# A change to a kernel

A Trainium2 kernel in Tile for eight cores. Each change is traced through the code before it is run; then its result is given, and at the end why.

## The inputs

From the reference program:

~~~python
D_MODEL = 1024
BATCH = 1
SEQ = 1024
DEPTH = 1
GDN_HEADS = 8
GDN_DK = 128
GDN_DV = 128
SSD_HEADS = 16
SSD_HEADDIM = 64
SSD_GROUPS = 2
SSD_STATE = 128
CONV_K = 4
CHUNK = 64
D_FF = 2816
FFN_CONV_K = 3
EPS = 1e-6
GDN_QK = GDN_HEADS * GDN_DK
GDN_V = GDN_HEADS * GDN_DV
SSD_D = SSD_HEADS * SSD_HEADDIM
SSD_BC = SSD_GROUPS * SSD_STATE
SSD_HPG = SSD_HEADS // SSD_GROUPS
MIX_WIDTH = GDN_V + SSD_D
GDN_CONV_CH = 2 * GDN_QK + GDN_V
SSD_CONV_CH = SSD_D + 2 * SSD_BC
IN_SPLITS = (GDN_QK, GDN_QK, GDN_V, GDN_V, GDN_HEADS, GDN_HEADS,
             SSD_D, SSD_D, SSD_BC, SSD_BC, SSD_HEADS)
D_IN_PROJ = sum(IN_SPLITS)
kernel_name = "hybrid_gdn_ssd_parallel_heads_convffn"
_drawn_inputs = setup_float32
def setup_float32(seed: int = 0) -> dict:
    key = jax.random.key(0)
    ks = jax.random.split(key, 24)
    f32 = jnp.float32
    L = DEPTH
    def nrm(k, shape, scale):
        return jax.random.normal(k, shape, f32) * scale
    def gain(k, shape):
        return 1.0 + 0.05 * jax.random.normal(k, shape, f32)
    def dt_bias(k, shape):
        dt = jnp.exp(jax.random.uniform(k, shape, f32, math.log(1e-3), math.log(1e-1)))
        return dt + jnp.log(-jnp.expm1(-dt))
    def a_log(k, shape):
        return jnp.log(jax.random.uniform(k, shape, f32, 1.0, 16.0))
    return {
        "x": nrm(ks[0], (BATCH, SEQ, D_MODEL), 1.0),
        "pre_mix_norm": gain(ks[1], (L, D_MODEL)),
        "w_in": nrm(ks[2], (L, D_MODEL, D_IN_PROJ), D_MODEL ** -0.5),
        "gdn_conv_w": nrm(ks[3], (L, CONV_K, GDN_CONV_CH), CONV_K ** -0.5),
        "gdn_a_log": a_log(ks[4], (L, GDN_HEADS)),
        "gdn_dt_bias": dt_bias(ks[5], (L, GDN_HEADS)),
        "gdn_norm_w": gain(ks[6], (L, GDN_DV)),
        "ssd_conv_w": nrm(ks[7], (L, CONV_K, SSD_CONV_CH), CONV_K ** -0.5),
        "ssd_conv_b": nrm(ks[8], (L, SSD_CONV_CH), 0.02),
        "ssd_a_log": a_log(ks[9], (L, SSD_HEADS)),
        "ssd_dt_bias": dt_bias(ks[10], (L, SSD_HEADS)),
        "ssd_d": gain(ks[11], (L, SSD_HEADS)),
        "ssd_norm_w": gain(ks[12], (L, SSD_D)),
        "w_out": nrm(ks[13], (L, MIX_WIDTH, D_MODEL), MIX_WIDTH ** -0.5),
        "post_mix_norm": gain(ks[14], (L, D_MODEL)),
        "pre_ffn_norm": gain(ks[15], (L, D_MODEL)),
        "w_up": nrm(ks[16], (L, D_MODEL, 2 * D_FF), D_MODEL ** -0.5),
        "ffn_conv_w": nrm(ks[17], (L, FFN_CONV_K, 2 * D_FF), FFN_CONV_K ** -0.5),
        "ffn_conv_b": nrm(ks[18], (L, 2 * D_FF), 0.02),
        "w_down": nrm(ks[19], (L, D_FF, D_MODEL), D_FF ** -0.5),
        "post_ffn_norm": gain(ks[20], (L, D_MODEL)),
    }
def setup_float32(seed=0):
    import zlib
    import numpy as np
    out = dict(_drawn_inputs(seed))
    spreads = {}
    factors = {'ssd_conv_b': 2.911, 'ffn_conv_b': 3.447}
    for name, (base, spread) in spreads.items():
        noise = np.random.default_rng([zlib.crc32(name.encode()), seed]).standard_normal(out[name].shape)
        drawn = base * np.exp(spread * noise) if base else spread * noise
        out[name] = __import__('jax').numpy.asarray(drawn.astype(out[name].dtype))
    for name, factor in factors.items():
        out[name] = (out[name] * factor).astype(out[name].dtype)
    return out
def setup_inputs():
    return {k: jnp.asarray(v).astype(jnp.bfloat16) for k, v in setup_float32(0).items()}
~~~

## The kernel

This version passes the check below. Parts that the changes do not touch are left out, as marked.

~~~python
import numpy as np
import ml_dtypes
import concourse.bass as bass
from concourse import mybir
from concourse.libnrt import PhysicalAddress, get_dma_mask_from_physical, logical_to_physical_core_id
BF = mybir.dt.bfloat16
F32 = mybir.dt.float32
ACT = mybir.ActivationFunctionType
ALU = mybir.AluOpType
GROUPS = [list(range(8))]
T = 1024
D = 1024
NCH = 8
P = 128
NB = 22
W = 130
EPS = 1e-6
LAT = 0.16
class Sched:
    def __init__(self, nbanks):
        self.free = {}
        self.ev = {}
        self.aset = None
        self.bank_free = [0.0] * nbanks
        self.use = {}
        self.cap = {}
        self.owner = {}
    def done(self, name, t):
        self.ev[name] = t
    def put(self, i, t):
        self.use[self.owner[i]] -= 1
        self.bank_free[i] = t
    def run(self, gens):
        st = [[g, next(g)] for g in gens]
        while st:
            moved = True
            while moved:
                moved = False
                for e in list(st):
                    r = e[1]
                    if r[0] == "wait" and all(n in self.ev for n in r[1]):
                        moved |= self._send(st, e, max(self.ev[n] for n in r[1]))
                    elif r[0] == "bank":
# ... lines 44 to 80 left out
    def _send(self, st, e, v):
        try:
            e[1] = e[0].send(v)
        except StopIteration:
            st[:] = [o for o in st if o is not e]
        return True
def input_shard_spec():
    return {"x": (None, ("core_a", "core_b", "hbm"), None)}
def _consts():
    i = np.arange(128)
    ident = np.eye(128)
# ... lines 92 to 104 left out
    ones = np.ones((128, 128))
# ... lines 106 to 110 left out
    flag[::4, 1] = 0.0
    return cb, cf, flag.astype(ml_dtypes.bfloat16)
def kernel(tc, ins, outs):
    nc = tc.nc
    V, S, PE, G, SP = nc.vector, nc.scalar, nc.tensor, nc.gpsimd, nc.sync
# ... lines 116 to 122 left out
    er_d = [nc.dram_tensor(f"decay_rows{j}", [16, 128], BF) for j in range(2)]
    def bc(ap, n):
        return ap.unsqueeze(len(ap.shape)).to_broadcast(list(ap.shape) + [n])
    with tc.sbuf_pool(name="outer", bufs=1) as po:
        xw = po.tile([P, D], BF, name="xw", tag="xw")
        SP.dma_start(out=xw[:], in_=x[:, :])
        pid = SP.partition_id()
        jpe = PE.partition_id() % 4
        grp = pid // 4
        CB = po.tile([P, cb_np.shape[1]], BF, name="CB")
        CF = po.tile([P, cf_np.shape[1]], F32, name="CF")
        ident, ones = CB[:, 0:128], CB[:, 128:256]
        m_strict, m_incl = CB[:, 256:384], CB[:, 384:512]
        sel = CB[:, 512:528]
        lev = [CB[:, 528 + 128 * l:656 + 128 * l] for l in range(7)]
        identf, onesf, triu = CF[:, 0:128], CF[:, 128:256], CF[:, 256:384]
        w_out_t = po.tile([P, 16, D], BF, name="w_out_t")
        xT = po.tile([P, 8, W], BF, name="xT")
        vec = po.tile([P, 256], F32, name="vec")
        sndg = po.tile([P, 8, W], BF, name="sndg", tag="sndg")
        snds = po.tile([P, 8, W], BF, name="snds", tag="snds")
        flag = po.tile([P, 2], F32, name="flag")
        rcvg = po.tile([P, 8, W], BF, name="rcvg", tag="rcvg")
        rcvs = po.tile([P, 8, W], BF, name="rcvs", tag="rcvs")
        HB = 528
        hTt = po.tile([P, 8 * 512 + 8 * HB], BF, name="hT", tag="hT")
        hTa = hTt[:, 0:4096].rearrange("p (r f) -> p r f", r=8)
        hTb = hTt[:, 4096:4096 + 8 * HB].rearrange("p (r f) -> p r f", r=8)
        def hs_(k, c0, n=1):
            v = hTa if k < 4 else hTb
            v = v[:, c0:c0 + n, (k % 4) * 128:(k % 4) * 128 + 128]
            return v if n > 1 else v[:, 0, :]
        def load_wu(dst, g):
            wu = ins["w_up"][0].rearrange("(k p) c -> p k c", p=P)
            for h in range(2):
                SP.dma_start(out=dst[:, :, 2 * h:2 * h + 2, :].rearrange("p k b c -> p k (b c)"),
                             in_=wu[:, :, h * 2816 + g * 256:h * 2816 + (g + 1) * 256])
        with tc.sbuf_pool(name="ph1", bufs=1) as p1, tc.psum_pool(name="ps1", bufs=1) as pp:
            bcAll = p1.tile([P, 8, 512], BF, name="bcAll")
            with tc.collective(replica_groups=GROUPS, shared_outs=[hTa, hTb, bcAll[:], rcvg[:], rcvs[:]], sems=5) as cc:
                def mk(i, dt=F32, n=512):
                    return pp.tile([P, n], dt, name="bank", tag=f"bk{i}")
# ... lines 165 to 167 left out
                def t1(shape, name, dt=F32):
                    return p1.tile(shape, dt, name=name)
                win = po.tile([P, 8, 1032], BF, name="win", tag="win")
# ... lines 171 to 174 left out
                sndh = p1.tile([P, 512 + HB], BF, name="sndh", tag="sndh")
                gate0 = t1([P, 2], "gate0", BF)
                xh = t1([P, 16], "xh", BF)
                LSET = "natural_log_exp_and_others"
# ... lines 179 to 186 left out
                def ldw(n):
                    SP.dma_start(out=win[:, :, off[n]:off[n] + 128], in_=w_in_r[:, :, bass.ds(cols[n], 128)])
# ... lines 189 to 195 left out
                def start():
                    wz = p1.tile([P, 512], BF, name="wz", tag="oz0")
                    G.memset(wz[:], 0.0)
                    jt = p1.tile([P, D], BF, name="junk", tag="junk")
                    warm = mk(7)
                    def heat(n):
                        for _ in range(n):
                            PE.matmul(warm[:], wz[:, 0:128], wz[:], start=True, stop=True)
# ... lines 204 to 227 left out
                    cc.remote_dma_broadcast_einops(hTb, sndh[:, 512:1040], remote_sem=cc.sems[1], repeat="R p f -> S p R f")
                    cc.wait_inc(cc.sems[0], 16, acquire=[hTa])
                    cc.wait_inc(cc.sems[1], 16, acquire=[hTb])
                    sc.done("hA", 10.0)
                    sc.done("hB", 13.2)
# ... lines 233 to 283 left out
                def cpy(eng, out, in_):
                    if eng == "ACT":
                        S.copy(out, in_)
                    else:
                        V.tensor_copy(out, in_)
                def copy_cost(n, deps):
                    return ("ANY", [("ACT", 0.06 + n * 0.000833), ("DVE", 0.07 + n * 0.00104)], deps)
# ... lines 291 to 318 left out
                def s_bc():
                    i, t = yield ("bank", "ms")
                    b = mk(i)
                    t = yield ("PE", 0.1, [t, 22.0])
                    PE.matmul(b[:, 0:10], ones[0:1, :], srow[0:1, 0:10], start=True, stop=True)
                    t = yield ("DVE", 0.1, [t])
                    V.tensor_copy(scf[:, 0:6], b[:, 0:6])
                    V.tensor_copy(scf[0:64, 6:7], b[0:64, 6:7])
                    V.tensor_copy(scf[64:128, 6:7], b[64:128, 7:8])
                    V.tensor_copy(flag[:], b[:, 8:10])
                    sc.put(i, t)
                    sc.done("bc", t)
                warr = {"k": 4, "q": 5.5, "v": 12, "B": 16, "C": 25.5, "x": 27, "za": 28.5, "zs": 30}
                def proj_mm(ps, n, hf, k0):
                    for k in (k0, k0 + 1):
                        PE.matmul(ps[:].rearrange("p (c f) -> p c f", f=P), win[:, k, off[n]:off[n] + 128], hs_(k, 4 * hf, 4), start=(k == 0), stop=(k == 7))
                def cin_for(n):
                    if n in zt_:
                        cin[n] = zt_[n]
                    elif n not in cin:
                        cin[n] = p1.tile([P, T + 4], BF, name="cin_" + n, tag=f"cin{order.index(n) % 3}")
                        G.memset(cin[n][:, 0:4], 0.0)
# ... lines 341 to 375 left out
                def s_conv(lst):
                    for n, hf in lst:
                        t = yield ("wait", [f"ci{n}{hf}", "dg" + n] + ([] if n in "kq" else ["EE0", "EE1"]))
                        i, tb = yield ("bank", "cv")
                        cp = mk(i)
# ... lines 381 to 393 left out
                def s_convV():
                    for hf in range(2):
                        t = yield ("wait", [f"civ{hf}", "vecA"])
                        cv = p1.tile([P, 512], F32, name="cv", tag="sndh")
# ... lines 398 to 413 left out
                def s_bcx():
# ... lines 415 to 447 left out
                    cc.remote_dma_broadcast_einops(bcAll[:], sndbc[:].rearrange("p j f -> p (j f)"), remote_sem=cc.sems[4], repeat="R p f -> S p R f")
                    cc.wait_inc(cc.sems[4], 16, acquire=[bcAll[:]])
                    for j, n in enumerate("BC"):
                        SP.dma_start(out=cout[n][:].rearrange("p (r f) -> p r f", r=4), in_=bcAll[:, bass.ds(grp * 4, 4), 256 * j:256 * j + 256])
# ... lines 452 to 456 left out
                def s_z():
                    t = yield ("wait", ["EE0", "EE1"])
                    for n, zt in (("za", zA), ("zs", zS)):
                        tz = yield ("wait", [f"ci{n}0", f"ci{n}1"])
                        t = yield ("ACT", 0.95, [t, tz], "S")
                        S.activation(zt[:], zt[:], ACT.Silu)
                    sc.done("z", t)
# ... lines 464 to 470 left out
                EXI = t1([P, 64], "EXI")
                RW = t1([P, 32], "RW")
                nb = t1([P, 8], "nb")
                t8, t9 = t1([P, 8], "t8"), t1([P, 8], "t9")
                EX = t1([P, 64], "EX")
# ... lines 476 to 478 left out
                RS, EXR = [], []
# ... lines 480 to 578 left out
                sqk = p1.tile([P, 2, T], BF, name="sqk", tag="sqYZ")
# ... lines 580 to 601 left out
                kb = p1.tile([P, 8, P], BF, name="kb", tag="xt0")
                vb = p1.tile([P, 8, P], BF, name="vb", tag="xt1")
                LT = p1.tile([P, 8, P], BF, name="LT", tag="xt2")
                qd = p1.tile([P, 8, P], BF, name="qd", tag="xt3")
                PK = t1([P, 8, 2, P], "PK", BF)
                YZ = p1.tile([P, 8, 2, P], BF, name="YZ", tag="sqYZ")
                QM = t1([P, 8, 2, P], "QM", BF)
                Sst = p1.tile([P, 8, P], BF, name="Sst", tag="xt5")
                def ch4(ap):
                    return ap.rearrange("p (c f) -> p c f", f=P)
# ... lines 612 to 653 left out
                XX = [None, None]
                def lv(t):
                    return t.unsqueeze(1).to_broadcast([P, 4, P])
                def s_G(g):
# ... lines 658 to 660 left out
                    for pr in range(2):
# ... lines 662 to 678 left out
                        EE = p1.tile([P, 2, 2, P], BF, name="EE", tag=f"EE{g}{pr}")
# ... lines 680 to 693 left out
                    cl = p1.tile([P, 6, 4, P], BF, name="cl", tag=f"cl{g}")
                    tc_ = {}
                    c1 = p1.tile([P, 4, P], BF, name="c1", tag=f"vv{g}", bufs=2)
                    t = yield ("DVE", 0.34, tl)
                    V.tensor_tensor(c1[:], LT[:, cs, :], lv(lev[0]), op=ALU.mult)
                    xxn = p1.tile([P, 4, 2, P], BF, name="xx0", tag=f"xx{g}", bufs=2)
# ... lines 700 to 716 left out
                    for l in range(1, 7):
# ... lines 718 to 726 left out
                        vv = p1.tile([P, 4, P], BF, name="vv", tag=f"vv{g}", bufs=2)
# ... lines 728 to 737 left out
                        xxn = p1.tile([P, 4, 2, P], BF, name="xxn", tag=f"xx{g}", bufs=2)
# ... lines 739 to 757 left out
                def s_W(g):
                    t0 = yield ("wait", [f"T{g}", f"prep{g}"])
                    for pr in range(2):
                        c0 = 4 * g + 2 * pr
# ... lines 762 to 800 left out
                def sil0():
                    return ["cov1", "cox1", "z"]
                def sil():
                    return [f"co{n}1" for n in "xBC"] + ["z"]
                def s_O(g):
# ... lines 806 to 815 left out
                    osq = p1.tile([P, 512], BF, name="osq", tag=f"osq{g}")
                    ts = yield ("ACT", 0.5, [t])
                    S.activation(osq[:], op_[:], ACT.Square)
                    oz = p1.tile([P, 512], BF, name="oz", tag=f"oz{g}")
# ... lines 820 to 827 left out
                    orl = p1.tile([P, 512], F32, name="orl", tag=("junk", "sndh")[g])
# ... lines 829 to 831 left out
                    orr = p1.tile([P, 512], BF, name="orr", tag=f"osq{g}")
# ... lines 833 to 838 left out
                xdd = p1.tile([P, 8, P], BF, name="xdd", tag="xt6")
                bt = p1.tile([P, 8, P], BF, name="bt", tag="xt4")
                cdec = t1([P, 2, T], "cdec", BF)
                Spad = t1([P, 8, 2, P], "Spad", BF)
                GT = t1([P, 8, 2, P], "GT", BF)
# ... lines 844 to 847 left out
                def s_S1(g):
                    cs = slice(4 * g, 4 * g + 4)
                    t0 = yield ("wait", [f"cox{g}", f"coB{g}", "xds"])
                    i, tb = yield ("bank", "ss")
                    tx = mk(i, BF)
# ... lines 853 to 898 left out
                def s_S2(g):
                    t0 = yield ("wait", [f"coC{g}", "row1"])
                    for h in range(2):
                        t = yield ("DVE", 0.34, [t0])
                        V.tensor_tensor(cdec[:, h, 512 * g:512 * g + 512], cdec[:, h, 512 * g:512 * g + 512], cout["C"][:, 512 * g:512 * g + 512], op=ALU.mult)
                    sc.done(f"cd{g}", t)
                def s_S3(g):
                    t0 = yield ("wait", ["cox1", "cov1", "coB0", "T0", "RS1", "xds"])
                    for pr in range(2):
                        c0 = 4 * g + 2 * pr
# ... lines 909 to 917 left out
                        EL = p1.tile([P, 2, 2, P], BF, name="EL", tag=f"EE{g}{pr}")
# ... lines 919 to 934 left out
                def s_Y(g):
# ... lines 936 to 947 left out
                    yt = p1.tile([P, 512], BF, name="yt", tag=f"yt{g}")
# ... lines 949 to 951 left out
                    t = yield ("DVE", 0.34, [t])
                    V.tensor_tensor(snds[:, 4 * g:4 * g + 4, 2:W], ch4(yt[:]), ch4(zS[:, 512 * g:512 * g + 512]), op=ALU.mult)
                    sc.done(f"Y{g}", t)
                def s_halo():
                    t = yield ("wait", ["O0", "O1"])
                    t = yield ("DVE", 0.1, [t])
                    V.tensor_copy(sndg[:, 1:8, 0:2], sndg[:, 0:7, W - 2:W])
                def s_halo2():
                    t = yield ("wait", ["Y0", "Y1"])
                    t = yield ("DVE", 0.1, [t])
                    V.tensor_copy(snds[:, 1:8, 0:2], snds[:, 0:7, W - 2:W])
                def s_fold():
                    yield ("wait", ["vecB", "T0"])
                    for k in range(8, 16):
                        yield ("G", 4.6, [35.0])
                        G.tensor_scalar(w_out_t[:, k, :], w_out_t[:, k, :], ssd_w[:, k - 8:k - 7], None, op0=ALU.mult)
                def s_misc():
                    tv = yield ("wait", ["vecB", "bc", "EE0", "EE1"])
                    t = yield ("DVE", 0.1, [tv])
                    V.tensor_scalar(xT[:, :, 0:2], xh[:].rearrange("p (k f) -> p k f", f=2), flag[:, 0:1], None, op0=ALU.mult)
                    i, tb = yield ("bank", "ms")
                    fps = mk(i, BF)
                    t = yield ("PE", 0.2, [tb])
                    PE.transpose(fps[:, 0:128], frow0[:], ident)
                    PE.transpose(fps[:, 128:176], frow1[:], ident[0:48, 0:48])
                    t = yield ("DVE", 0.3, [t])
                    V.tensor_copy(vec[:, 64:240], fps[:, 0:176])
                    sc.put(i, t)
                kq = [(n, hf) for n in "kq" for hf in range(2)]
                vx = [(n, hf) for n in "vx" for hf in range(2)]
                zz = [(n, hf) for n in ("za", "zs") for hf in range(2)]
                with tc.manual_schedule(engines={mybir.EngineType.PE, mybir.EngineType.Activation, mybir.EngineType.DVE, mybir.EngineType.Pool}):
                    sc.aset = "L"
                    sc.run([s_vec(), s_bc(), s_vec2(), s_conv(kq), s_norm(), s_scal(), s_bcx(), s_conv([("x", 0), ("x", 1)]), s_G(0), s_G(1), s_W(0), s_state(), s_W(1), s_prep(0), s_prep(1), s_prepv(0), s_prepv(1), s_convV(), s_O(0), s_O(1), s_halo(),
                            s_S1(0), s_S1(1), s_S2(0), s_S2(1), s_S3(0), s_S3(1), s_Y(0), s_Y(1), s_halo2()]
                           + [s_proj0(kq), s_sps(), s_proj(vx + zz), s_z(), s_misc(), s_fold()])
                wu_a = [po.tile([P, 2, 8, 4, P], BF, name=f"wu_a{j}", tag=t) for j, t in enumerate(("hT", "win"))]
                for g in range(4):
                    load_wu(wu_a[g // 2][:, g % 2], g)
                for snd, rcv, sm in ((sndg, rcvg, 2), (snds, rcvs, 3)):
                    cc.remote_dma_broadcast_einops(rcv[:], snd[:], remote_sem=cc.sems[sm], rearrange="R P S F -> S P R F")
                cc.wait_inc(cc.sems[2], 16, acquire=[rcvg[:]])
                cc.wait_inc(cc.sems[3], 16, acquire=[rcvs[:]])
        fw = [vec[:, 64 + 44 * k:108 + 44 * k] for k in range(3)]
        fb = vec[:, 196:240]
        with tc.sbuf_pool(name="ph2", bufs=1, reuse_waits="tile") as p2:
            gate = p2.tile([P, 2], BF, name="gate")
            SPM = {mybir.EngineType.SP}
            wu_b = p2.tile([P, 7, 8, 4, P], BF, name="wu_b")
            w_dn = p2.tile([P, NB, D], BF, name="w_dn")
            spm = tc.manual_schedule(engines=SPM)
            spm.__enter__()
            SP.dma_start(out=gate[:], in_=rcvs[:, 7, 0:2])
            for g in range(7):
                load_wu(wu_b[:, g], g + 4)
            wdr = ins["w_down"][0].rearrange("(k p) c -> p k c", p=P)
            for a, b in ((0, 6), (6, 12), (12, 17), (17, 22)):
                SP.dma_start(out=w_dn[:, a:b, :], in_=wdr[:, a:b, :])
            pfn = p2.tile([P, D], BF, name="pfn")
            SP.dma_start(out=pfn[:], in_=ins["post_ffn_norm"][0].partition_broadcast(P))
            spm.__exit__(None, None, None)
            MAN = {mybir.EngineType.PE, mybir.EngineType.Activation, mybir.EngineType.DVE}
            with tc.psum_pool(name="ps2", bufs=8) as pp, tc.manual_schedule(engines=MAN):
                def bank(dt=F32, n=512):
                    return pp.tile([P, n], dt, name="bank", tag="bank")
                sq = po.tile([P, 8, W], BF, name="sq", tag="sndg")
                mw = po.tile([P, 8, W], BF, name="mw", tag="snds")
                ms = po.tile([P, 8, W], BF, name="ms", tag="rcvs")
                V.tensor_tensor(sq[:], rcvs[:], rcvs[:], op=ALU.mult)
                gp = bank()
                mbs = [bank() for m in range(7)]
                def mix_g(m):
                    for r in range(8):
                        PE.matmul(mbs[m][:, 0:W], w_out_t[:, r, m * P:(m + 1) * P], rcvg[:, r, :], start=(r == 0), stop=False)
                def mix_s(m):
                    for r in range(8):
                        PE.matmul(mbs[m][:, 0:W], w_out_t[:, 8 + r, m * P:(m + 1) * P], ys[:, r, :], start=False, stop=(r == 7))
                    S.activation(ms[:, m, :], mbs[m][:, 0:W], ACT.Square)
                    V.tensor_scalar(mw[:, m, :], mbs[m][:, 0:W], post_w[:, m:m + 1], None, op0=ALU.mult)
                for m in range(4):
                    mix_g(m)
                for gq in range(2):
                    for r in range(4):
                        PE.matmul(gp[:, gq * W:(gq + 1) * W], ones, sq[:, 4 * gq + r, :], start=(r == 0), stop=(r == 3))
                gr = p2.tile([P, 2 * W], F32, name="gr")
                S.activation(gr[:], gp[:, 0:2 * W], ACT.Ln, scale=1.0 / 512, bias=EPS)
                grb = p2.tile([P, 2, W], BF, name="grb")
                S.activation(grb[:].rearrange("p g f -> p (g f)"), gr[:], ACT.Exp, scale=-0.5)
                ys = p2.tile([P, 8, W], BF, name="ys", tag="ys")
                for gq in range(2):
                    V.tensor_tensor(ys[:, 4 * gq:4 * gq + 4, :], rcvs[:, 4 * gq:4 * gq + 4, :], grb[:, gq, :].unsqueeze(1).to_broadcast([P, 4, W]), op=ALU.mult)
                for m in range(4, 7):
                    mix_g(m)
                mix_s(0)
                mbs.append(bank())
                mix_g(7)
                for m in range(1, 7):
                    mix_s(m)
                rp1 = bank()
                def acc1(m):
                    PE.matmul(rp1[:, 0:W], ones, ms[:, m, :], start=(m == 0), stop=(m == 7))
                mix_s(7)
                for m in range(8):
                    acc1(m)
                def fin_rms(rp, name):
                    rl = p2.tile([P, W], F32, name=name + "l")
                    S.activation(rl[:], rp[:, 0:W], ACT.Ln, scale=1.0 / D, bias=EPS)
                    rb = p2.tile([P, W], BF, name=name + "b")
                    S.activation(rb[:], rl[:], ACT.Exp, scale=-0.5)
                    return rb[:].unsqueeze(1).to_broadcast([P, 4, W])
                x1T = po.tile([P, 8, W], BF, name="x1T", tag="rcvg")
                h2T = p2.tile([P, 8, W], BF, name="h2T", tag="ys")
                rb = fin_rms(rp1, "r1")
                rp2 = bank()
                for q in range(2):
                    hs = slice(4 * q, 4 * q + 4)
                    V.tensor_tensor(mw[:, hs], mw[:, hs], rb, op=ALU.mult)
                    V.tensor_tensor(x1T[:, hs], mw[:, hs], xT[:, hs], op=ALU.add)
                    S.activation(sq[:, hs], x1T[:, hs], ACT.Square)
                    for m in range(4 * q, 4 * q + 4):
                        PE.matmul(rp2[:, 0:W], ones, sq[:, m, :], start=(m == 0), stop=(m == 7))
                x1w = po.tile([P, 8, W], BF, name="x1w", tag="snds")
                for m in range(8):
                    V.tensor_scalar(x1w[:, m, :], x1T[:, m, :], pff_w[:, m:m + 1], None, op0=ALU.mult)
                rb2 = fin_rms(rp2, "r2")
                for q in range(2):
                    hs = slice(4 * q, 4 * q + 4)
                    V.tensor_tensor(h2T[:, hs], x1w[:, hs], rb2, op=ALU.mult)
                x1 = po.tile([P, D], BF, name="x1", tag="xw")
                for q4 in range(2):
                    xp = bank(BF, 512)
                    for k in range(4):
                        PE.transpose(xp[:, k * P:(k + 1) * P], x1T[:, 4 * q4 + k, 2:W], ident)
                    V.tensor_copy(x1[:, 512 * q4:512 * q4 + 512], xp[:])
            with tc.psum_pool(name="ps3", bufs=1) as pp:
                fT = p2.tile([P, NB, P], BF, name="fT")
                dps = [pp.tile([P, 512], F32, name=f"dn{n}") for n in range(2)]
                pend = {}
                def up(b):
                    res = []
                    for h in range(2):
                        g, s = b // 2, 2 * h + b % 2
                        wt = wu_a[g // 2][:, g % 2] if g < 4 else wu_b[:, g - 4]
                        ps = pp.tile([P, W], F32, name="up", tag="up", bufs=5)
                        for k in range(8):
                            PE.matmul(ps[:], wt[:, k, s, :], h2T[:, k, :], start=(k == 0), stop=(k == 7))
                        cidx = h * 22 + b
                        t0 = p2.tile([P, P], F32, name="t0", tag=f"t0{h}", bufs=3)
                        S.activation(t0[:], ps[:, 2:W], ACT.Identity, scale=fw[2][:, cidx:cidx + 1], bias=fb[:, cidx:cidx + 1])
                        if h == 0 and b > 0:
                            up_silu(b - 1)
                        t1_ = p2.tile([P, P], F32, name="t1_", tag=f"t1{h}", bufs=3)
                        V.scalar_tensor_tensor(t1_[:], ps[:, 1:W - 1], fw[1][:, cidx:cidx + 1], t0[:], op0=ALU.mult, op1=ALU.add)
                        t2 = p2.tile([P, P], BF, name="t2", tag=f"t2{h}", bufs=4)
                        V.scalar_tensor_tensor(t2[:], ps[:, 0:W - 2], fw[0][:, cidx:cidx + 1], t1_[:], op0=ALU.mult, op1=ALU.add)
                        res.append(t2)
                    pend[b] = res
                def up_silu(b):
                    res = pend[b]
                    sg = p2.tile([P, P], BF, name="sg", tag="sg", bufs=4)
                    S.activation(sg[:], res[0][:], ACT.Silu)
                    eng = G if b < NB - 4 else V
                    eng.tensor_tensor(fT[:, b, :], sg[:], res[1][:], op=ALU.mult)
                def down(b, n):
                    if True:
                        PE.matmul(dps[n][:], fT[:, b, :], w_dn[:, b, 512 * n:512 * n + 512], start=(b == 0), stop=(b == NB - 1))
                LAG = 10
                fss = p2.tile([P, 2], F32, name="fss")
                frs = p2.tile([P, 2], F32, name="frs")
                fin = po.tile([P, 4, 256], BF, name="fin", tag="rcvs")
                tts = []
                with tc.manual_schedule(engines=MAN):
                    for b in range(NB):
                        up(b)
                        if b == NB - 1:
                            up_silu(b)
                            S.preload_act_table_set(LSET)
                        if b >= LAG:
                            for n in range(2):
                                down(b - LAG, n)
                    for n in range(2):
                        for b in range(NB - LAG, NB):
                            down(b, n)
                        jq = p2.tile([P, 512], BF, name="jq", tag="jq")
                        S.activation(jq[:], dps[n][:], ACT.Square, accum_out=fss[:, n:n + 1])
                        tt = p2.tile([P, 512], BF, name="tt", tag=f"tt{n}")
                        V.tensor_tensor(tt[:], dps[n][:], pfn[:, 512 * n:512 * n + 512], op=ALU.mult)
                        tts.append(tt)
                        if n == 0:
                            V.tensor_scalar(frs[:, 0:1], fss[:, 0:1], 1.0 / D, EPS, op0=ALU.mult, op1=ALU.add)
                    S.activation(frs[:, 1:2], fss[:, 1:2], ACT.Ln, scale=1.0 / D, bias=frs[:, 0:1])
                    S.activation(frs[:, 1:2], frs[:, 1:2], ACT.Exp, scale=-0.5)
                    for q in range(4):
                        V.scalar_tensor_tensor(fin[:, q, :], tts[q // 2][:, 256 * (q % 2):256 * (q % 2) + 256], frs[:, 1:2], x1[:, 256 * q:256 * q + 256], op0=ALU.mult, op1=ALU.add)
                evb = [po.tile([P, 2, 7, 256], BF, name=f"every{n}", tag=("hT", "win")[n]) for n in range(2)]
                evs = [evb[q // 2][:, q % 2] for q in range(4)]
                NQ = 4
                ov = out.rearrange("(r p) d -> p r d", p=P)
                with tc.collective(replica_groups=GROUPS, shared_outs=[e[:] for e in evb], sems=NQ) as cc:
                    for arm in tc.SwitchCoreId([mybir.EngineType.Pool, mybir.EngineType.SP], n=256):
                        r = arm.logical % 8
                        base = arm.logical - r
                        phys = [logical_to_physical_core_id(base + q, arm.node_id_4, trn_type="TRN2") for q in range(8)]
                        for n in range(NQ):
                            cs = slice(256 * n, 256 * n + 256)
                            if r != 0:
                                dst = PhysicalAddress.from_phys(phys[0])
                                cc.remote_dma(evs[n][:, r - 1, :], fin[:, n, :], remote_sem=cc.sems[n], pid=dst.pnc, routing_id=arm.pa.rid,
                                              dma_engine_mask=get_dma_mask_from_physical(phys[r], phys[0]))
                            else:
                                SP.dma_start(out=ov[:, 0, cs], in_=fin[:, n, :])
                        if r == 0:
                            cc.wait_entry_barrier(synchronizes=[])
                            inc = sum(bin(get_dma_mask_from_physical(phys[q], phys[0])).count("1") for q in range(1, 8))
                            for n in range(NQ):
                                cc.wait_inc(cc.sems[n], inc, acquire=[evs[n]])
                                SP.dma_start(out=ov[:, 1:8, 256 * n:256 * n + 256], in_=evs[n])
~~~

## The check

Each version is built for the chip and then run in the instruction-level simulator with its race detector on. The run must end, and the outputs must be finite and agree with the reference within bounds. A version can fail by a data race, a semaphore race, a deadlock, NaN or inf, wrong values, a read of memory that it has not written, or a refusal by the build. The simulator fills memory that was never written with NaN and refuses most reads of bytes that still belong to an earlier tile. Tile gives a tile its slot at its first write; tiles of one tag take their slots in the order in which the code first writes them, while other ready work may be reordered; a deadlock over slots is found when the kernel is built.

## Change 1, to the kernel above

~~~diff
--- before.py
+++ after.py
@@ -124,8 +124,9 @@
     def bc(ap, n):
         return ap.unsqueeze(len(ap.shape)).to_broadcast(list(ap.shape) + [n])
     with tc.sbuf_pool(name="outer", bufs=1) as po:
-        xw = po.tile([P, D], BF, name="xw", tag="xw")
-        SP.dma_start(out=xw[:], in_=x[:, :])
+        xw = po.tile([P, 8 * W], BF, name="xw", tag="xw")
+        pw2 = po.tile([P, 8], F32, name="pw2")
+        SP.dma_start(out=xw[:, 0:D], in_=x[:, :])
         pid = SP.partition_id()
         jpe = PE.partition_id() % 4
         grp = pid // 4
@@ -136,7 +137,7 @@
         sel = CB[:, 512:528]
         lev = [CB[:, 528 + 128 * l:656 + 128 * l] for l in range(7)]
         identf, onesf, triu = CF[:, 0:128], CF[:, 128:256], CF[:, 256:384]
-        w_out_t = po.tile([P, 16, D], BF, name="w_out_t")
+        w_out_t = po.tile([P, 16, D], BF, name="w_out_t", tag="w_out_t")
         xT = po.tile([P, 8, W], BF, name="xT")
         vec = po.tile([P, 256], F32, name="vec")
         sndg = po.tile([P, 8, W], BF, name="sndg", tag="sndg")
@@ -965,10 +966,15 @@
                     for k in range(8, 16):
                         yield ("G", 4.6, [35.0])
                         G.tensor_scalar(w_out_t[:, k, :], w_out_t[:, k, :], ssd_w[:, k - 8:k - 7], None, op0=ALU.mult)
+                xTw = po.tile([P, 8, W], BF, name="xTw", tag="xw")
                 def s_misc():
                     tv = yield ("wait", ["vecB", "bc", "EE0", "EE1"])
                     t = yield ("DVE", 0.1, [tv])
                     V.tensor_scalar(xT[:, :, 0:2], xh[:].rearrange("p (k f) -> p k f", f=2), flag[:, 0:1], None, op0=ALU.mult)
+                    V.tensor_tensor(pw2[:], post_w, pff_w, op=ALU.mult)
+                    for k in range(8):
+                        yield ("G", 0.574, [t])
+                        G.tensor_scalar(xTw[:, k, :], xT[:, k, :], pff_w[:, k:k + 1], None, op0=ALU.mult)
                     i, tb = yield ("bank", "ms")
                     fps = mk(i, BF)
                     t = yield ("PE", 0.2, [tb])
@@ -1002,24 +1008,27 @@
             spm = tc.manual_schedule(engines=SPM)
             spm.__enter__()
             SP.dma_start(out=gate[:], in_=rcvs[:, 7, 0:2])
-            for g in range(7):
-                load_wu(wu_b[:, g], g + 4)
             wdr = ins["w_down"][0].rearrange("(k p) c -> p k c", p=P)
-            for a, b in ((0, 6), (6, 12), (12, 17), (17, 22)):
-                SP.dma_start(out=w_dn[:, a:b, :], in_=wdr[:, a:b, :])
+            for it in (0, 1, 2, (0, 6), 3, 4, (6, 12), 5, 6, (12, 17), (17, 22)):
+                if isinstance(it, int):
+                    load_wu(wu_b[:, it], it + 4)
+                else:
+                    SP.dma_start(out=w_dn[:, it[0]:it[1], :], in_=wdr[:, it[0]:it[1], :])
             pfn = p2.tile([P, D], BF, name="pfn")
             SP.dma_start(out=pfn[:], in_=ins["post_ffn_norm"][0].partition_broadcast(P))
             spm.__exit__(None, None, None)
             MAN = {mybir.EngineType.PE, mybir.EngineType.Activation, mybir.EngineType.DVE}
-            with tc.psum_pool(name="ps2", bufs=8) as pp, tc.manual_schedule(engines=MAN):
-                def bank(dt=F32, n=512):
-                    return pp.tile([P, n], dt, name="bank", tag="bank")
+            with tc.psum_pool(name="ps2", bufs=1) as pp, tc.manual_schedule(engines=MAN):
+                def mk2(i, dt=F32, n=512):
+                    return pp.tile([P, n], dt, name="bank", tag=f"b{i}")
                 sq = po.tile([P, 8, W], BF, name="sq", tag="sndg")
                 mw = po.tile([P, 8, W], BF, name="mw", tag="snds")
                 ms = po.tile([P, 8, W], BF, name="ms", tag="rcvs")
-                V.tensor_tensor(sq[:], rcvs[:], rcvs[:], op=ALU.mult)
-                gp = bank()
-                mbs = [bank() for m in range(7)]
+                mwp = p2.tile([P, 8, W], BF, name="mwp")
+                V.tensor_tensor(sq[:, 0:4], rcvs[:, 0:4], rcvs[:, 0:4], op=ALU.mult)
+                S.activation(sq[:, 4:8], rcvs[:, 4:8], ACT.Square)
+                gp = mk2(7)
+                mbs = [mk2(m) for m in range(7)]
                 def mix_g(m):
                     for r in range(8):
                         PE.matmul(mbs[m][:, 0:W], w_out_t[:, r, m * P:(m + 1) * P], rcvg[:, r, :], start=(r == 0), stop=False)
@@ -1027,7 +1036,8 @@
                     for r in range(8):
                         PE.matmul(mbs[m][:, 0:W], w_out_t[:, 8 + r, m * P:(m + 1) * P], ys[:, r, :], start=False, stop=(r == 7))
                     S.activation(ms[:, m, :], mbs[m][:, 0:W], ACT.Square)
-                    V.tensor_scalar(mw[:, m, :], mbs[m][:, 0:W], post_w[:, m:m + 1], None, op0=ALU.mult)
+                    V.tensor_scalar(mwp[:, m, :], mbs[m][:, 0:W], pw2[:, m:m + 1], None, op0=ALU.mult)
+                    S.activation(mw[:, m, :], mbs[m][:, 0:W], ACT.Copy, scale=post_w[:, m:m + 1])
                 for m in range(4):
                     mix_g(m)
                 for gq in range(2):
@@ -1043,108 +1053,135 @@
                 for m in range(4, 7):
                     mix_g(m)
                 mix_s(0)
-                mbs.append(bank())
+                mbs.append(mk2(7))
                 mix_g(7)
-                for m in range(1, 7):
+                for m in range(1, 8):
                     mix_s(m)
-                rp1 = bank()
-                def acc1(m):
+                rp1 = mk2(0)
+                for m in range(8):
                     PE.matmul(rp1[:, 0:W], ones, ms[:, m, :], start=(m == 0), stop=(m == 7))
-                mix_s(7)
-                for m in range(8):
-                    acc1(m)
                 def fin_rms(rp, name):
                     rl = p2.tile([P, W], F32, name=name + "l")
                     S.activation(rl[:], rp[:, 0:W], ACT.Ln, scale=1.0 / D, bias=EPS)
                     rb = p2.tile([P, W], BF, name=name + "b")
                     S.activation(rb[:], rl[:], ACT.Exp, scale=-0.5)
-                    return rb[:].unsqueeze(1).to_broadcast([P, 4, W])
+                    return rb
                 x1T = po.tile([P, 8, W], BF, name="x1T", tag="rcvg")
+                x1w = p2.tile([P, 8, W], BF, name="x1w")
                 h2T = p2.tile([P, 8, W], BF, name="h2T", tag="ys")
-                rb = fin_rms(rp1, "r1")
-                rp2 = bank()
+                rb1 = fin_rms(rp1, "r1")[:].unsqueeze(1).to_broadcast([P, 4, W])
+                rp2 = mk2(1)
                 for q in range(2):
                     hs = slice(4 * q, 4 * q + 4)
-                    V.tensor_tensor(mw[:, hs], mw[:, hs], rb, op=ALU.mult)
+                    V.tensor_tensor(mwp[:, hs], mwp[:, hs], rb1, op=ALU.mult)
+                    V.tensor_tensor(x1w[:, hs], mwp[:, hs], xTw[:, hs], op=ALU.add)
+                for q in range(2):
+                    hs = slice(4 * q, 4 * q + 4)
+                    V.tensor_tensor(mw[:, hs], mw[:, hs], rb1, op=ALU.mult)
                     V.tensor_tensor(x1T[:, hs], mw[:, hs], xT[:, hs], op=ALU.add)
                     S.activation(sq[:, hs], x1T[:, hs], ACT.Square)
-                    for m in range(4 * q, 4 * q + 4):
-                        PE.matmul(rp2[:, 0:W], ones, sq[:, m, :], start=(m == 0), stop=(m == 7))
-                x1w = po.tile([P, 8, W], BF, name="x1w", tag="snds")
-                for m in range(8):
-                    V.tensor_scalar(x1w[:, m, :], x1T[:, m, :], pff_w[:, m:m + 1], None, op0=ALU.mult)
-                rb2 = fin_rms(rp2, "r2")
-                for q in range(2):
-                    hs = slice(4 * q, 4 * q + 4)
-                    V.tensor_tensor(h2T[:, hs], x1w[:, hs], rb2, op=ALU.mult)
-                x1 = po.tile([P, D], BF, name="x1", tag="xw")
-                for q4 in range(2):
-                    xp = bank(BF, 512)
-                    for k in range(4):
-                        PE.transpose(xp[:, k * P:(k + 1) * P], x1T[:, 4 * q4 + k, 2:W], ident)
-                    V.tensor_copy(x1[:, 512 * q4:512 * q4 + 512], xp[:])
-            with tc.psum_pool(name="ps3", bufs=1) as pp:
-                fT = p2.tile([P, NB, P], BF, name="fT")
-                dps = [pp.tile([P, 512], F32, name=f"dn{n}") for n in range(2)]
+                fT = po.tile([P, NB, P], BF, name="fT", tag="w_out_t")
+                NEARLY = 3
+                ubank = [0]
                 pend = {}
+                late = []
+                rb2 = []
+                def evac(ps, h, b, src):
+                    cidx = h * 22 + b
+                    t0 = p2.tile([P, P], F32, name="t0", tag=f"t0{h}", bufs=3)
+                    S.activation(t0[:], src[:, 2:W], ACT.Identity, scale=fw[2][:, cidx:cidx + 1], bias=fb[:, cidx:cidx + 1])
+                    if h == 0 and b > 0:
+                        up_silu(b - 1)
+                    t1_ = p2.tile([P, P], F32, name="t1_", tag=f"t1{h}", bufs=3)
+                    V.scalar_tensor_tensor(t1_[:], src[:, 1:W - 1], fw[1][:, cidx:cidx + 1], t0[:], op0=ALU.mult, op1=ALU.add)
+                    t2 = p2.tile([P, P], BF, name="t2", tag=f"t2{h}", bufs=4)
+                    V.scalar_tensor_tensor(t2[:], src[:, 0:W - 2], fw[0][:, cidx:cidx + 1], t1_[:], op0=ALU.mult, op1=ALU.add)
+                    pend.setdefault(b, []).append(t2)
+                def evac_late(ps, h, b):
+                    u = p2.tile([P, W], F32, name="u", tag="u", bufs=2)
+                    V.tensor_tensor(u[:], ps[:, 0:W], rb2[0][:], op=ALU.mult)
+                    evac(ps, h, b, u)
+                def flush():
+                    while late and rb2:
+                        evac_late(*late.pop(0))
                 def up(b):
-                    res = []
+                    rhs = x1w if b < NEARLY else h2T
                     for h in range(2):
                         g, s = b // 2, 2 * h + b % 2
                         wt = wu_a[g // 2][:, g % 2] if g < 4 else wu_b[:, g - 4]
-                        ps = pp.tile([P, W], F32, name="up", tag="up", bufs=5)
+                        ps = mk2(2 + ubank[0] % 5)
+                        ubank[0] += 1
                         for k in range(8):
-                            PE.matmul(ps[:], wt[:, k, s, :], h2T[:, k, :], start=(k == 0), stop=(k == 7))
-                        cidx = h * 22 + b
-                        t0 = p2.tile([P, P], F32, name="t0", tag=f"t0{h}", bufs=3)
-                        S.activation(t0[:], ps[:, 2:W], ACT.Identity, scale=fw[2][:, cidx:cidx + 1], bias=fb[:, cidx:cidx + 1])
-                        if h == 0 and b > 0:
-                            up_silu(b - 1)
-                        t1_ = p2.tile([P, P], F32, name="t1_", tag=f"t1{h}", bufs=3)
-                        V.scalar_tensor_tensor(t1_[:], ps[:, 1:W - 1], fw[1][:, cidx:cidx + 1], t0[:], op0=ALU.mult, op1=ALU.add)
-                        t2 = p2.tile([P, P], BF, name="t2", tag=f"t2{h}", bufs=4)
-                        V.scalar_tensor_tensor(t2[:], ps[:, 0:W - 2], fw[0][:, cidx:cidx + 1], t1_[:], op0=ALU.mult, op1=ALU.add)
-                        res.append(t2)
-                    pend[b] = res
+                            PE.matmul(ps[:, 0:W], wt[:, k, s, :], rhs[:, k, :], start=(k == 0), stop=(k == 7))
+                        if b < NEARLY:
+                            late.append((ps, h, b))
+                            flush()
+                        else:
+                            evac(ps, h, b, ps)
                 def up_silu(b):
                     res = pend[b]
                     sg = p2.tile([P, P], BF, name="sg", tag="sg", bufs=4)
                     S.activation(sg[:], res[0][:], ACT.Silu)
                     eng = G if b < NB - 4 else V
                     eng.tensor_tensor(fT[:, b, :], sg[:], res[1][:], op=ALU.mult)
+                up(0)
+                up(1)
+                for m in range(8):
+                    PE.matmul(rp2[:, 0:W], ones, sq[:, m, :], start=(m == 0), stop=(m == 7))
+                rb2.append(fin_rms(rp2, "r2"))
+                flush()
+                up(2)
+                for q in range(2):
+                    hs = slice(4 * q, 4 * q + 4)
+                    V.tensor_tensor(h2T[:, hs], x1w[:, hs], rb2[0][:].unsqueeze(1).to_broadcast([P, 4, W]), op=ALU.mult)
+                x1 = po.tile([P, 8 * W], BF, name="x1", tag="xw")
+                LAG = 12
+                CS = [(0, 512), (512, 768), (768, 1024)]
+                dps = [mk2(i) for i in (0, 7)]
                 def down(b, n):
-                    if True:
-                        PE.matmul(dps[n][:], fT[:, b, :], w_dn[:, b, 512 * n:512 * n + 512], start=(b == 0), stop=(b == NB - 1))
-                LAG = 10
-                fss = p2.tile([P, 2], F32, name="fss")
+                    c0, c1 = CS[n]
+                    PE.matmul(dps[n][:, 0:c1 - c0], fT[:, b, :], w_dn[:, b, c0:c1], start=(b == 0), stop=(b == NB - 1))
+                fss = p2.tile([P, 3], F32, name="fss")
                 frs = p2.tile([P, 2], F32, name="frs")
-                fin = po.tile([P, 4, 256], BF, name="fin", tag="rcvs")
+                fin = po.tile([P, 1024], BF, name="fin", tag="rcvs")
                 tts = []
-                with tc.manual_schedule(engines=MAN):
-                    for b in range(NB):
-                        up(b)
-                        if b == NB - 1:
-                            up_silu(b)
-                            S.preload_act_table_set(LSET)
-                        if b >= LAG:
-                            for n in range(2):
-                                down(b - LAG, n)
-                    for n in range(2):
-                        for b in range(NB - LAG, NB):
-                            down(b, n)
-                        jq = p2.tile([P, 512], BF, name="jq", tag="jq")
-                        S.activation(jq[:], dps[n][:], ACT.Square, accum_out=fss[:, n:n + 1])
-                        tt = p2.tile([P, 512], BF, name="tt", tag=f"tt{n}")
-                        V.tensor_tensor(tt[:], dps[n][:], pfn[:, 512 * n:512 * n + 512], op=ALU.mult)
-                        tts.append(tt)
-                        if n == 0:
-                            V.tensor_scalar(frs[:, 0:1], fss[:, 0:1], 1.0 / D, EPS, op0=ALU.mult, op1=ALU.add)
-                    S.activation(frs[:, 1:2], fss[:, 1:2], ACT.Ln, scale=1.0 / D, bias=frs[:, 0:1])
-                    S.activation(frs[:, 1:2], frs[:, 1:2], ACT.Exp, scale=-0.5)
-                    for q in range(4):
-                        V.scalar_tensor_tensor(fin[:, q, :], tts[q // 2][:, 256 * (q % 2):256 * (q % 2) + 256], frs[:, 1:2], x1[:, 256 * q:256 * q + 256], op0=ALU.mult, op1=ALU.add)
-                evb = [po.tile([P, 2, 7, 256], BF, name=f"every{n}", tag=("hT", "win")[n]) for n in range(2)]
-                evs = [evb[q // 2][:, q % 2] for q in range(4)]
+                for b in range(3, NB):
+                    up(b)
+                    if b in (5, 7):
+                        q4 = (b - 5) // 2
+                        xp = mk2(1, BF, 512)
+                        for k in range(4):
+                            PE.transpose(xp[:, k * P:(k + 1) * P], x1T[:, 4 * q4 + k, 2:W], ident)
+                        S.copy(x1[:, 512 * q4:512 * q4 + 512], xp[:])
+                    if b == 9:
+                        dps.append(mk2(1))
+                    if b == NB - 1:
+                        up_silu(b)
+                        S.preload_act_table_set(LSET)
+                    if b >= LAG:
+                        for n in range(3):
+                            down(b - LAG, n)
+                for n in range(3):
+                    for b in range(NB - LAG, NB):
+                        down(b, n)
+                    c0, c1 = CS[n]
+                    jq = p2.tile([P, 512], BF, name="jq", tag="jq")
+                    S.activation(jq[:, 0:c1 - c0], dps[n][:, 0:c1 - c0], ACT.Square, accum_out=fss[:, n:n + 1])
+                    tt = p2.tile([P, c1 - c0], BF, name="tt", tag=f"tt{n}")
+                    V.tensor_tensor(tt[:], dps[n][:, 0:c1 - c0], pfn[:, c0:c1], op=ALU.mult)
+                    tts.append(tt)
+                    if n == 1:
+                        V.tensor_tensor(frs[:, 0:1], fss[:, 0:1], fss[:, 1:2], op=ALU.add)
+                        V.tensor_scalar(frs[:, 0:1], frs[:, 0:1], 1.0 / D, EPS, op0=ALU.mult, op1=ALU.add)
+                S.activation(frs[:, 1:2], fss[:, 2:3], ACT.Ln, scale=1.0 / D, bias=frs[:, 0:1])
+                S.activation(frs[:, 1:2], frs[:, 1:2], ACT.Exp, scale=-0.5)
+                for c0, w in [(0, 384), (384, 128), (512, 256), (768, 128), (896, 128)]:
+                    n = 0 if c0 < 512 else 1 if c0 < 768 else 2
+                    V.scalar_tensor_tensor(fin[:, c0:c0 + w], tts[n][:, c0 - CS[n][0]:c0 - CS[n][0] + w], frs[:, 1:2], x1[:, c0:c0 + w], op0=ALU.mult, op1=ALU.add)
+            if True:
+                pieces = [(0, 384), (384, 384), (768, 128), (896, 128)]
+                evb = [po.tile([P, 2, 7 * 384], BF, name="every0", tag="hT"), po.tile([P, 2, 7 * 128], BF, name="every1", tag="win")]
+                evs = [evb[q // 2][:, q % 2].rearrange("p (r f) -> p r f", r=7) for q in range(4)]
                 NQ = 4
                 ov = out.rearrange("(r p) d -> p r d", p=P)
                 with tc.collective(replica_groups=GROUPS, shared_outs=[e[:] for e in evb], sems=NQ) as cc:
@@ -1153,16 +1190,16 @@
                         base = arm.logical - r
                         phys = [logical_to_physical_core_id(base + q, arm.node_id_4, trn_type="TRN2") for q in range(8)]
                         for n in range(NQ):
-                            cs = slice(256 * n, 256 * n + 256)
+                            cs = slice(pieces[n][0], pieces[n][0] + pieces[n][1])
                             if r != 0:
                                 dst = PhysicalAddress.from_phys(phys[0])
-                                cc.remote_dma(evs[n][:, r - 1, :], fin[:, n, :], remote_sem=cc.sems[n], pid=dst.pnc, routing_id=arm.pa.rid,
+                                cc.remote_dma(evs[n][:, r - 1, :], fin[:, cs], remote_sem=cc.sems[n], pid=dst.pnc, routing_id=arm.pa.rid,
                                               dma_engine_mask=get_dma_mask_from_physical(phys[r], phys[0]))
                             else:
-                                SP.dma_start(out=ov[:, 0, cs], in_=fin[:, n, :])
+                                SP.dma_start(out=ov[:, 0, cs], in_=fin[:, cs])
                         if r == 0:
                             cc.wait_entry_barrier(synchronizes=[])
                             inc = sum(bin(get_dma_mask_from_physical(phys[q], phys[0])).count("1") for q in range(1, 8))
                             for n in range(NQ):
                                 cc.wait_inc(cc.sems[n], inc, acquire=[evs[n]])
-                                SP.dma_start(out=ov[:, 1:8, 256 * n:256 * n + 256], in_=evs[n])
+                                SP.dma_start(out=ov[:, 1:8, pieces[n][0]:pieces[n][0] + pieces[n][1]], in_=evs[n])
~~~

### Trace

1. The hunks in order.
 - `xw` grows to `[P, 8 * W]` (1040 bf16), loaded in `0:D`; new `pw2` [P,8] F32.
 - `w_out_t` gets an explicit tag.
 - `xTw` is a second tile on tag `xw`. `s_misc` gains one DVE multiply into `pw2` and eight Pool multiplies into `xTw`.
 - SP order: `w_dn` loads interleave with `wu_b` loads.
 - PSUM: one pool with tags b0..b7 replaces `ps2`/`ps3`. `sq` is split over DVE and ACT. `mwp` (p2) is new, and `mw` moves to an ACT Copy.
 - Second norm: `x1w` in p2, `fT` on tag `w_out_t`, blocks 0..2 projected before normalization, new `u`.
 - Tail: three column groups, LAG 12, `fin` [P,1024], pieces 384/384/128/128, new `evb` shapes.

2. Tag `xw`. The order of first writes is `xw` (SP load), `xTw` (Pool in `s_misc`), `x1` (`S.copy` at b=5). Does any read of `xw` come after `xTw` begins? The printed scheduled and phase 2 code names no such read. The lines of `start` that read `xw` are left out; whether they use a full `xw[:]`, now 1040 wide, cannot be read. Columns 1024:1040 are unwritten in `xw`, and no printed line reads them. `xTw` is read last by `V.tensor_tensor(x1w[:, hs], mwp[:, hs], xTw[:, hs], op=ALU.add)`, and `x1` is first written after that in trace order. Only 1024 columns of `x1` are written, and the last read ends at 896+128=1024.

3. Who writes the sources of `xTw`? Columns 0:2 of `xT` come from the DVE op directly above; columns 2:W are written in left-out lines. `pff_w` and `post_w` are also set in left-out lines, necessarily earlier, since everything from `s_misc` onward is printed and does not assign them. The generator waits on `"vecB"`, the event `s_fold` also takes before it uses `ssd_w`. The later `vec[:, 64:240]` copy covers exactly the 176 columns of `fw`/`fb` (3*44+44). Pool operands are all SBUF with an F32 [P,1] scalar, the same form as the `s_fold` operation. The Trainium skill's GPSIMD page warns that consecutive Pool instructions are no barrier between its cores; here each `k` writes its own columns and partition p reads only partition p, so no core depends on another.

4. Could the Pool yields stall the scheduler? `("G", 0.574, [t])` has the form of `("G", 4.6, [35.0])`, and the `ms` bank is requested only after the eight trips, so no bank is held during them. `run` is partly left out, but the request kind is already used.

5. PSUM banks. b7: `gp`, then `mbs[7]`, then `dps[1]`. b0: `mbs[0]`, `rp1`, `dps[0]`. b1: `mbs[1]`, `rp2`, xp (b=5), xp (b=7), `dps[2]` (made at b=9, first written at b=12). Ups: `2 + ubank[0] % 5` gives b2,b3 (b=0), b4,b5 (b=1), b6,b2 (b=2), b3,b4 (b=3), and for b=21 counts 42,43 give b4,b5. Ups never reach b0, b1 or b7. Each tile fits 2 KiB, and no two open accumulation groups share a bank.

6. Does the reuse of b2 at b=2, h=1 close a cycle? It needs the DVE `u` of (0,h=0). That `u` needs `rb2`, whose `rp2` matmuls stand on PE after `up(1)` and before `up(2)`. PE order is up0, up1, rp2, up2; every wait points backwards. The same holds for `mix_g(7)` on b7: it waits for the ACT Ln on `gp`, issued before the `mix_s` ACT work.

7. ACT and DVE both read `mbs[m]`: Square on ACT, `mwp` on DVE, and now Copy on ACT. The PSUM page of the Trainium skill makes simultaneous reads of one bank and quadrant a collision. Tile's bank tracking serializes same-bank pairs within a tensor in trace order, giving ACT, DVE, ACT. The Copy has a [P,1] scale, and ACTIVATE accepts pointer scale operands.

8. Late blocks. `up(0)` and `up(1)` append (0,0),(0,1),(1,0),(1,1) while `rb2` is empty. The flush then runs: (1,0) calls `up_silu(0)`, and `pend[0]` already has two entries. `up(2)` flushes each half at once, and its h=0 calls `up_silu(1)`. b=3 h=0 calls `up_silu(2)`, complete by then; b=21 is closed explicitly. `u` has two slots; the third write follows t2 of the first on DVE, and its ACT reader t0 depends only on that earlier `u`.

9. Values: `x1w` = mix·post·pff·rb1 + xT·pff, which is x1·pff. Early matmuls use it unscaled, and `u = ps*rb2` applies the per-token factor, which depends only on the column. The conv then sees the same numbers as with `h2T`. `ps` is the only PSUM operand of that multiply.

10. Slots in po. `fT` on `w_out_t` is first written by Pool for block 0 and waits for the last `mix_s(7)` matmul, which no later Pool work feeds. Size is 5632 of 32768 bytes. `x1T` on `rcvg` comes after `mix_g(7)`. `ms` on `rcvs` is written in `mix_s(0)` after the `sq` and `ys` reads and the gate DMA. `fin` (2048 bytes) fits the `rcvs` slot of 2080, and the last `ms` read precedes it. `h2T` on `ys` follows all `mix_s`. `sq` is rewritten after the `gp` matmuls. The p2 change is about -5632 + 2080 + 2080 + 1040 bytes, so it shrinks; po gains 64 bytes. The phase 1 total cannot be formed.

11. SP list: items 0..6 give all seven `wu_b` groups and the four `w_dn` ranges cover 0:22. No consumer precedes its load; Tile orders each matmul on its DMA.

12. Down: b=12..21 issue rows 0..9, then `range(10, 22)` the rest, so start at row 0 and stop at row 21 both occur. Widths are 512, 256, 256, and `fss` has three columns. The `frs` column 0 is (fss0+fss1)/D+EPS, and Ln adds fss2/D. `fin` pieces: 0..384 and 384..512 from tts[0], 512..768 from tts[1], 768..896 from tts[2] at 0, 896..1024 at 128. The 1024 columns are covered once.

13. Gather. `evb[0]` is 2×2688 elements (10752 bytes) in `hT` of 16640; `evb[1]` is 2×896 in `win`. The views are [P,7,384] twice and [P,7,128] twice, matching `pieces`. Piece 1 (384..768) spans two DVE writes, and the DMA reads `fin[:, cs]`, so both are dependencies. Core 0 waits for `inc` from seven senders on each semaphore `n`, with masks as before and one semaphore per piece; the entry barrier remains.

14. No fault follows from the printed lines. The riskiest new access is `xTw` in the `xw` slot. Its writer stands in `s_misc`, its only reader is the `x1w` addition, and `x1` takes the slot only at b=5. What remains open is a full-width use of `xw` inside `start` and the small phase 1 growth. The forecast is that the version passes.

Verdict before the run: it passes the check (chance of passing: 83 in 100).

### Result

The version passed the check.

## Why change 1 passed

A near version was refused by the build:

~~~text
ValueError: Not enough space for pool "ph2" with 129.9375 kb per partition, max_allocated=0 in MemoryType.SB. There was 125.9375 kb per partition left
Pool allocated at kernel.py:1086
~~~

From that version to this one:

~~~diff
--- before.py
+++ after.py
@@ -138,5 +138,5 @@
         lev = [CB[:, 528 + 128 * l:656 + 128 * l] for l in range(7)]
         identf, onesf, triu = CF[:, 0:128], CF[:, 128:256], CF[:, 256:384]
-        w_out_t = po.tile([P, 16, D], BF, name="w_out_t")
+        w_out_t = po.tile([P, 16, D], BF, name="w_out_t", tag="w_out_t")
         xT = po.tile([P, 8, W], BF, name="xT")
         vec = po.tile([P, 256], F32, name="vec")
@@ -1081,5 +1081,5 @@
                     V.tensor_tensor(x1T[:, hs], mw[:, hs], xT[:, hs], op=ALU.add)
                     S.activation(sq[:, hs], x1T[:, hs], ACT.Square)
-                fT = p2.tile([P, NB, P], BF, name="fT")
+                fT = po.tile([P, NB, P], BF, name="fT", tag="w_out_t")
                 NEARLY = 3
                 ubank = [0]
~~~

The place where the near version failed is SBUF space in pool `ph2`. The change adds `mwp` and `x1w` (2080 bytes each) and two `u` buffers (520 bytes each, padded to 544), 5248 bytes in all.

In the near version `fT` was still `p2.tile([P, NB, P], BF, name="fT")`, 22 × 128 × 2 = 5632 bytes. Adding up the `ph2` tiles with each slot padded to 32 bytes gives 133056 bytes, exactly the message's 129.9375 kb. Only 125.9375 kb was left, so it was 4 kb short.

The line that keeps this version right is `fT = po.tile([P, NB, P], BF, name="fT", tag="w_out_t")`. It removes 5.5 kb from `ph2`, leaving 124.4375 kb and 1.5 kb spare. `po` does not grow by this line, because tiles of one tag share a slot of the largest size and `w_out_t` takes 32768 bytes.

The reuse is safe in time. The last reads of `w_out_t` are the matmuls of `mix_s(7)`. The first `fT` write, in `up_silu(0)`, comes after them in the code and feeds none of them, so its wait closes no cycle.

The deciding rule, that a pool must fit in the space left, comes from the message.

The trace in hindsight. The forecast was right. Step 10 decided it: it set the removed 5632 bytes of `fT` against `mwp`, `x1w` and `u`, and saw that `fT` waits for the `mix_s(7)` matmuls. It stopped at the net change; the `ph2` total can be formed from printed lines and leaves 1536 bytes.

Step 2 left open how `start` reads `xw`, step 3 inferred from `"vecB"` that `post_w` and `pff_w` are ready, and step 4 rested on the partly printed `run`. The pass settles these doubts, and the phase 1 growth, for the build and simulator; a chip was not run.

To carry over. When a change adds tiles to a nearly full pool and moves another tile onto an old tag, add up the pool in padded bytes against the space left, and check that the old tile's last reader precedes the new tile's first write without depending on it.
